# A change to a kernel

A Trainium2 kernel in Tile for eight cores. Each change is traced through the code before it is run; then its result is given, and at the end why.

## The inputs

From the reference program:

~~~python
D_MODEL = 1024
BATCH = 1
SEQ = 512
DEPTH = 1
HEAD_DIM = 64
N_HEADS_A = 8
N_HEADS_B = 8
DIL_PATTERNS = ((128, 1), (512, 4), (2048, 16))
BAND_BLOCK = 128
ROT_DIM = HEAD_DIM // 4
ROPE_THETA = 500000.0
NSA_GROUPS = 2
NSA_HPG = N_HEADS_B // NSA_GROUPS
CMP_LEN = 32
CMP_STRIDE = 16
CMP_HIDDEN = 4 * HEAD_DIM
SLC_BLOCK = 64
SLC_TOPK = 16
WIN = 512
Q_CHUNK = 128
D_FF = 2816
CONV_W = 3
ALPHA = (2 * DEPTH) ** 0.25
BETA = (8 * DEPTH) ** -0.25
LN_EPS = 1e-5
NEG = -1e30
MIX_WIDTH = (N_HEADS_A + N_HEADS_B) * HEAD_DIM
IN_SPLITS = (N_HEADS_A * HEAD_DIM,) * 3 + (N_HEADS_B * HEAD_DIM,) + (NSA_GROUPS * HEAD_DIM,) * 6 + (N_HEADS_B * 3,)
IN_WIDTH = sum(IN_SPLITS)
kernel_name = 'hybrid_dilated_nsa_convffn'
_first_inputs = setup_float32
_narrow_inputs = setup_float32
~~~

The reference program's inputs, by name, type and shape, before any split over the cores:

~~~text
x: bfloat16 [1, 512, 1024]
c: bfloat16 [1, 1024]
w_ada: bfloat16 [1, 1024, 6144]
b_ada: bfloat16 [1, 6144]
w_in: bfloat16 [1, 1024, 2840]
pe_cmp: bfloat16 [1, 32, 64]
w_ck1: bfloat16 [1, 2048, 256]
w_ck2: bfloat16 [1, 256, 64]
w_cv1: bfloat16 [1, 2048, 256]
w_cv2: bfloat16 [1, 256, 64]
w_o: bfloat16 [1, 1024, 1024]
ln1_g: bfloat16 [1, 1024]
ln1_b: bfloat16 [1, 1024]
w_up: bfloat16 [1, 1024, 5632]
conv_w: bfloat16 [1, 3, 2816]
conv_b: bfloat16 [1, 2816]
w_down: bfloat16 [1, 2816, 1024]
ln2_g: bfloat16 [1, 1024]
ln2_b: bfloat16 [1, 1024]
~~~

## The kernel

This version passes the check below.

~~~python
import contextlib
import ml_dtypes
import numpy as np
from concourse import mybir
import concourse.bass as bass
AF = mybir.ActivationFunctionType
OP = mybir.AluOpType
AX = mybir.AxisListType
BF = mybir.dt.bfloat16
F32 = mybir.dt.float32
G8 = [list(range(8))]
ALL = ("core_a", "core_b", "hbm")
NEG = -1e30
ALPHA = 2.0 ** 0.25
EPS = 1e-5
IA = 0.625
NB = 128 * 16
NF = 132
def input_shard_spec():
    return {
        "x": (None, ALL, None),
        "conv_w": (None, None, ALL),
        "conv_b": (None, ALL),
    }
def _consts():
    q = np.arange(128)[:, None]
    k = np.arange(128)[None, :]
    am = []
    for off in (0, 1, 2):
        dist = q - k + 128 * off
        ok = dist >= 0
        cnt = (ok & (dist <= 128)).astype(int) + (ok & (dist % 4 == 0)) + (ok & (dist % 16 == 0))
        am.append(np.choose(cnt, [NEG, 0.0, 8.875, 14.0625]))
    caus = np.where(q >= k, 0.0, NEG)
    cmpm = np.full((128, 4, 32), NEG)
    for t in range(4):
        cmpm[:, t, :31] = np.where(np.arange(31)[None] * 16 + 31 <= q + 128 * t, 0.0, NEG)
    eye = np.eye(128)
    mats = [eye, -eye, IA * eye, am[2], am[2], am[1], am[0], am[1].T, am[2].T, am[2].T, caus, caus.T, cmpm.reshape(128, 128)]
    mats.insert(7, am[0].T)
    cb = np.concatenate(mats, 1).astype(np.float32).astype(ml_dtypes.bfloat16)
    P2 = np.where((q % 64) == (k % 64), 0.5, 0.0).astype(np.float32)
    cb = np.concatenate([P2.view(ml_dtypes.bfloat16), cb], 1)
    inv = 1.0 / (500000.0 ** (np.arange(0, 16, 2, dtype=np.float32) / 16))
    pos = np.arange(4)[None, :, None] * 128 + np.arange(128)[:, None, None]
    ang = pos.astype(np.float32) * inv.astype(np.float32)
    cos, sin = np.cos(ang), np.sin(ang)
    cos2 = np.concatenate([cos, cos], -1).reshape(128, 64)
    sinS = np.concatenate([-sin, sin], -1).reshape(128, 64)
    valid = ((np.arange(4)[None] * 128 + np.arange(128)[:, None]) >= 31).astype(np.float32)
    cf = np.concatenate([cos2, sinS, valid], 1).astype(np.float32)
    return cb, cf
def kernel(tc, ins, outs):
    nc = tc.nc
    V, S, P, T, SP = nc.vector, nc.scalar, nc.gpsimd, nc.tensor, nc.sync
    cb_np, cf_np = _consts()
    cb_d = nc.inline_tensor(cb_np, name="kc_bf")
    cf_d = nc.inline_tensor(cf_np, name="kc_f32")
    out = outs[0][0]
    sync_dep = mybir.DependencyInfo(mybir.DependencyClass.Sync, mybir.DependencyReason.DATA)
    ET = mybir.EngineType
    with contextlib.ExitStack() as es:
        pool = es.enter_context(tc.sbuf_pool(name="sb", bufs=1))
        wk = es.enter_context(tc.sbuf_pool(name="wk", bufs=2))
        d16 = es.enter_context(tc.sbuf_pool(name="d16", bufs=3))
        b8 = es.enter_context(tc.sbuf_pool(name="b8", bufs=2))
        pp = es.enter_context(tc.psum_pool(name="ps", bufs=7))
        ppd = es.enter_context(tc.psum_pool(name="psd", bufs=1))
        def ps(shape, dt=F32):
            return pp.tile(shape, dt, name="ps", tag="ps")
        def big8(nm):
            return b8.tile([128, 8, 512], BF, name=nm, tag="big8")
        def load(eng, dst, src, after=None):
            d = eng.dma_start(out=dst, in_=src)
            if after is not None:
                tc.add_manual_dep(d.ins, after.ins.name, sync_dep, reason="bulk load behind an exchange")
            return d
        es.enter_context(tc.manual_schedule(engines={ET.PE, ET.DVE, ET.Activation, ET.SP}))
        small = ppd.tile([128, 512], F32, name="small")
        pdum = small[:, 0:384]
        psm = small[:, 400:416]
        ppe = small[:, 416:424].bitcast(BF)
        pr3 = small[:, 424:432].bitcast(BF)
        def warm(src, n):
            while n > 0:
                cols = min(n, 384)
                T.matmul(pdum[:, 0:cols], src[:, 0:128], src[:, 0:cols], start=True, stop=True)
                n -= cols
        def gather(dst_src, nm, pat, kind="repeat"):
            with tc.collective(replica_groups=G8, shared_outs=[d for d, _ in dst_src], sems=len(dst_src), stream=nm) as cc:
                incs = [cc.remote_dma_broadcast_einops(d, s, remote_sem=cc.sems[i], **{kind: pat})
                        for i, (d, s) in enumerate(dst_src)]
                for i, (d, s) in enumerate(dst_src):
                    cc.wait_inc(cc.sems[i], incs[i], acquire=[d])
        wjunk = pool.tile([128, 512], BF, name="wjunk")
        V.memset(wjunk[:], 0.03)
        epst = pool.tile([128, 2], F32, name="epst")
        V.memset(epst[:, 0:1], 0.0)
        V.memset(epst[:, 1:2], EPS)
        onesb = pool.tile([128, 128], BF, name="onesb")
        V.memset(onesb[:], 1.0)
        qk = {}
        for nm in ("qA", "kA", "qL", "kL", "qW", "kW"):
            qk[nm] = pool.tile([128, 512], BF, name=nm)
            P.memset(qk[nm][64:128], 0.0)
            if nm[0] == "k":
                P.memset(qk[nm][64:65], 1.0)
        xs = pool.tile([128, 512], BF, name="xs")
        xv = ins["x"][0].rearrange("r (h c) -> h r c", h=2)
        SP.dma_start(out=xs[0:64], in_=xv[0])
        SP.dma_start(out=xs[64:128], in_=xv[1])
        rows = pool.tile([14, 128], BF, name="rows")
        S.dma_start(out=rows[0:8], in_=ins["c"][0].rearrange("(k p) -> k p", p=128))
        pid = SP.partition_id()
        cb = pool.tile([128, NB], BF, name="cb")
        cf = pool.tile([128, NF], F32, name="cf")
        S.dma_start(out=cb[:, 0:384], in_=cb_d[:, 0:384])
        S.preload_act_table_set("natural_log_exp_and_others")
        wad = ins["w_ada"][0].rearrange("(k p) n -> p k n", p=128)
        wa1 = pool.tile([128, 8, 256], BF, name="wa1")
        SP.dma_start(out=wa1[:], in_=wad[:, :, bass.ds(pid * 256, 256)])
        wi = ins["w_in"][0].rearrange("(k p) n -> p k n", p=128)
        wins = d16.tile([128, 2, 8, 355], BF, name="wins", tag="d16")
        win, wsc = wins[:, 0], wins[:, 1]
        b2 = ins["b_ada"][0]
        SP.dma_start(out=rows[8:10], in_=b2[bass.ds(pid * 256, 256)].rearrange("(k p) -> k p", p=128))
        SP.dma_start(out=win[:, :, 0:96], in_=wi[:, :, bass.ds(pid * 96 + 2048, 96)])
        for b in range(4):
            SP.dma_start(out=win[:, :, 96 + b * 64 : 160 + b * 64], in_=wi[:, :, bass.ds(pid * 64 + b * 512, 64)])
        P2 = cb[:, 0:256].bitcast(F32)
        ck = cb[:, 256:]
        ident, negid, identA = ck[:, 0:128], ck[:, 128:256], ck[:, 256:384]
        amN, amT = ck[:, 384:896], ck[:, 896:1408]
        caus, causT = ck[:, 1408:1536], ck[:, 1536:1664]
        cmpm = ck[:, 1664:1792].rearrange("p (t n) -> p t n", t=4)
        cos2 = cf[:, 0:64].rearrange("p (t d) -> p t d", t=4)
        sinS = cf[:, 64:128].rearrange("p (t d) -> p t d", t=4)
        valid = cf[:, 128:132]
        def ln_stats(z, nm, between=None, st=None):
            mv = pool.tile([128, 2], F32, name=nm + "mv")
            pm = ps([128, 4])
            if st is None:
                st = pool.tile([128, 6], F32, name=nm + "st")
                V.bn_stats(st[:], z)
            T.matmul(pm[:, 0:2], P2, epst[:], start=True, stop=False)
            V.bn_aggr(mv[:], st[:])
            V.scalar_tensor_tensor(mv[:, 1:2], mv[:, 0:1], mv[:, 0:1], mv[:, 1:2], op0=OP.mult, op1=OP.add)
            T.matmul(pm[:, 0:2], P2, mv[:], start=False, stop=True)
            if between is not None:
                between()
            r = pool.tile([128, 4], F32, name=nm + "r")
            V.tensor_copy(r[:, 0:2], pm[:, 0:2])
            V.scalar_tensor_tensor(r[:, 2:3], r[:, 0:1], r[:, 0:1], r[:, 1:2], op0=OP.mult, op1=OP.subtract)
            S.activation(r[:, 3:4], r[:, 2:3], AF.Ln, scale=-1.0)
            S.activation(r[:, 3:4], r[:, 3:4], AF.Exp, scale=-0.5)
            return r[:, 0:1], r[:, 3:4]
        def residual(z, ys, g, ax, st):
            cs_ = [slice(c * 256, c * 256 + 256) for c in range(2)]
            for op, c in ((0, 0), (1, 0), (0, 1), (2, 0), (1, 1), (2, 1)):
                zc = z[:, cs_[c]]
                if op == 0:
                    V.tensor_tensor(zc, ys[c][:, 0:256], g[:, cs_[c]], op=OP.mult)
                elif op == 1:
                    V.tensor_tensor(zc, zc, ax[:, cs_[c]], op=OP.add)
                else:
                    V.bn_stats(st[:, c], zc)
        def transposed(src, nm, scale=None):
            pt = [[ps([128, 128], BF) for _ in range(2)] for _ in range(2)]
            for h in range(2):
                for c in range(4):
                    T.transpose(pt[h][c // 2][:, c % 2 * 64 : c % 2 * 64 + 64], src[h * 64 : h * 64 + 64, c * 128 : c * 128 + 128],
                                ident[h * 64 : h * 64 + 64, h * 64 : h * 64 + 64])
            snd = pool.tile([128, 2, 4, 64], BF, name=nm + "snd")
            dst = big8(nm)
            last = []
            for h in range(2):
                for c in range(4):
                    kt = h * 4 + c
                    src_ = pt[h][c // 2][:, c % 2 * 64 : c % 2 * 64 + 64]
                    if scale is None:
                        if c % 2 == 0:
                            last.append((V.tensor_copy if c == 0 else S.copy)(
                                snd[:, h, c : c + 2].rearrange("p a b -> p (a b)"), pt[h][c // 2][:]))
                        continue
                    a, b = scale[0][:, kt : kt + 1], scale[1][:, kt : kt + 1]
                    if c < 2:
                        last.append(V.tensor_scalar(snd[:, h, c], src_, a, b, op0=OP.mult, op1=OP.add))
                    else:
                        last.append(S.activation(snd[:, h, c], src_, AF.Identity, bias=b, scale=a))
            gather([(dst[:, 4 * h : 4 * h + 4].rearrange("p k (r s) -> p k r s", r=8), snd[:, h]) for h in range(2)],
                   nm, "R p k s -> S p k R s")
            return dst, last
        mod = pool.tile([128, 48], F32, name="mod")
        def ada(w, n, boff, toff, nm):
            pm = ps([128, n])
            for i in range(n):
                for k in range(8):
                    T.matmul(pm[:, i : i + 1], w[:, k, i * 128 : i * 128 + 128], cs[:, k : k + 1], start=k == 0, stop=k == 7)
            my = pool.tile([128, n], F32, name=nm)
            V.tensor_tensor(my[:], pm[:], cT[:, boff : boff + n], op=OP.add)
            dst = mod[:, toff : toff + 8 * n]
            gather([(dst.rearrange("p (r n) -> p r n", n=n), my[:])], nm, "R p n -> S p R n")
        warm(wjunk, 4096)
        pr = ps([128, 16], BF)
        T.transpose(pr[:, 0:8], rows[0:8], ident[0:8, 0:8])
        cT = pool.tile([128, 14], F32, name="cT")
        ce = pool.tile([128, 8], F32, name="ce")
        cs = pool.tile([128, 8], BF, name="cs")
        def silu():
            V.tensor_copy(cT[:, 0:8], pr[:, 0:8])
            V.tensor_scalar(ce[:], cT[:, 0:8], -40.0, None, op0=OP.max)
            S.activation(ce[:], ce[:], AF.Exp, scale=-1.0)
            S.activation(ce[:], ce[:], AF.Ln, bias=1.0)
            S.activation(ce[:], ce[:], AF.Exp, scale=-1.0)
            V.tensor_tensor(cs[:], cT[:, 0:8], ce[:], op=OP.mult)
        mu, rs = ln_stats(xs[:], "l0", silu)
        warm(wjunk, 1536)
        xn = pool.tile([128, 512], BF, name="xn")
        V.tensor_scalar(xn[:], xs[:], mu, rs, op0=OP.subtract, op1=OP.mult)
        pr2 = ps([128, 16], BF)
        T.transpose(pr2[:, 0:10], rows[0:10], ident[0:10, 0:10])
        V.tensor_copy(cT[:, 8:10], pr2[:, 8:10])
        ada(wa1, 2, 8, 0, "ada1")
        uT, ev_u = transposed(xn, "uT")
        warm(wjunk, 5632)
        SP.dma_start(out=rows[10:14], in_=b2[bass.ds(pid * 512 + 2048, 512)].rearrange("(k p) -> k p", p=128))
        load(SP, win[:, :, 352:355], wi[:, :, bass.ds(pid * 3 + 2816, 3)], ev_u[-1])
        load(SP, cb[:, 384:], cb_d[:, 384:], ev_u[-1])
        SP.dma_start(out=cf[:], in_=cf_d[:, :])
        pet = pool.tile([16, 128], BF, name="pet")
        SP.dma_start(out=pet[:], in_=ins["pe_cmp"][0].rearrange("(a l) d -> a (l d)", l=2))
        sc1 = pool.tile([128, 8], F32, name="sc1")
        V.tensor_scalar(sc1[:], mod[:, 8:16], 1.0, None, op0=OP.add)
        sh1 = pool.tile([128, 8], BF, name="sh1")
        V.tensor_copy(sh1[:], mod[:, 0:8])
        brow = pool.tile([128, 355], BF, name="brow")
        P.memset(brow[:], 0.0)
        def fold_scale(lo, hi):
            for k in range(8):
                V.tensor_scalar(wsc[:, k, lo:hi], win[:, k, lo:hi], sc1[:, k : k + 1], None, op0=OP.mult)
        def fold_bias(lo, hi):
            pb = ps([1, 512])
            for k in range(8):
                T.matmul(pb[:, lo:hi], sh1[:, k : k + 1], win[:, k, lo:hi], start=k == 0, stop=k == 7)
            V.tensor_copy(brow[0:1, lo:hi], pb[:, lo:hi])
        def project(lo, hi, outs_, per):
            for h in range(2):
                for t in range(4):
                    for k in range(4 * h, 4 * h + 4):
                        T.matmul(outs_[t], uT[:, k, t * 128 : t * 128 + 128], wsc[:, k, lo:hi],
                                 start=k == 0 and t % per == 0, stop=False)
            for t in range(4):
                T.matmul(outs_[t], onesb[:], brow[:, lo:hi], start=False, stop=t % per == per - 1)
        nat = pool.tile([128, 4, 352], BF, name="nat")
        kvall = pool.tile([128, 4, 768], BF, name="kvall")
        fold_scale(0, 96)
        fold_bias(0, 96)
        fold_scale(96, 352)
        fold_bias(96, 352)
        pj = [ps([128, 2, 96]) for _ in range(2)]
        project(0, 96, [pj[t // 2][:, t % 2] for t in range(4)], 2)
        S.copy(nat[:, 0:2, 256:352], pj[0][:])
        ev_kv = S.copy(nat[:, 2:4, 256:352], pj[1][:])
        warm(wjunk, 1024)
        V.tensor_tensor(wsc[:, :, 352:355], win[:, :, 352:355], sc1[:].unsqueeze(2).to_broadcast([128, 8, 3]), op=OP.mult)
        for k in range(8):
            T.matmul(psm[0:1, 0:3], sh1[:, k : k + 1], win[:, k, 352:355], start=k == 0, stop=k == 7)
        V.tensor_copy(brow[0:1, 352:355], psm[0:1, 0:3])
        gather([(kvall[:].rearrange("p t (r f) -> p t r f", r=8), nat[:, :, 256:352])], "kv", "R p t f -> S p t R f")
        wcs = d16.tile([128, 2, 16, 256], BF, name="wcs", tag="d16")
        wc = {"ck": wcs[:, 0], "cv": wcs[:, 1]}
        for n1 in ("ck", "cv"):
            src = ins["w_%s1" % n1][0].rearrange("(k p) n -> p k n", p=128)
            for i in range(2):
                load(SP, wc[n1][:, 8 * i : 8 * i + 8], src[:, 8 * i : 8 * i + 8], ev_kv)
            wc[n1 + "2"] = pool.tile([128, 2, 64], BF, name="w2" + n1)
            load(SP, wc[n1 + "2"][:], ins["w_%s2" % n1][0].rearrange("(k p) n -> p k n", p=128), ev_kv)
        wa2 = big8("wa2")
        for i in range(2):
            load(SP, wa2[:, :, i * 256 : i * 256 + 256], wad[:, :, bass.ds(pid * 512 + 2048 + i * 256, 256)], ev_kv)
        wo = pool.tile([128, 8, 1024], BF, name="wo")
        for i in range(2):
            for hh in range(2):
                load(SP, wo[hh * 64 : hh * 64 + 64, 4 * i : 4 * i + 4],
                     ins["w_o"][0][hh * 512 + i * 256 : hh * 512 + i * 256 + 256].rearrange("(k p) n -> p k n", p=64), ev_kv)
        crow = pool.tile([4, 384], BF, name="crow")
        SP.dma_start(out=crow[0:3, 0:352], in_=ins["conv_w"][0])
        SP.dma_start(out=crow[3:4, 0:352], in_=ins["conv_b"][0:1])
        wup = pool.tile([128, 8, 704], BF, name="wup")
        wu = ins["w_up"][0].rearrange("(k p) n -> p k n", p=128)
        for at, off, n in ((0, 0, 352), (352, 2816 + 320, 32), (384, 2816, 320)):
            for kk in range(2):
                load(SP, wup[:, 4 * kk : 4 * kk + 4, at : at + n],
                     wu[:, 4 * kk : 4 * kk + 4, bass.ds(pid * 352 + off, n)], ev_kv)
        lnv = pool.tile([128, 4, 512], BF, name="lnv")
        for i, n1 in enumerate(("ln1_g", "ln1_b", "ln2_g", "ln2_b")):
            for hh in range(2):
                load(SP, lnv[hh * 64 : hh * 64 + 64, i], ins[n1][0:1, hh * 512 : hh * 512 + 512].partition_broadcast(64), ev_kv)
        wdn = [d16.tile([128, 8, 1024], BF, name="wdn%d" % t, tag="d16") for t in range(3)]
        wd = ins["w_down"][0].rearrange("(r f) n -> f r n", r=8)
        def load_down(pieces, after):
            for t, i in pieces:
                fs = 128 if t < 2 else 96
                load(SP, wdn[t][:fs, 2 * i : 2 * i + 2], wd[t * 128 : t * 128 + fs, 2 * i : 2 * i + 2], after)
        def rope(eng, tv, n, nm, t0=0):
            nt = tv.shape[1]
            a = pool.tile([128, nt, n, 16], F32, name=nm + "a")
            b = pool.tile([128, nt, n, 16], F32, name=nm + "b")
            cc_ = cos2[:, t0 : t0 + nt].unsqueeze(2).to_broadcast([128, nt, n, 16])
            ss_ = sinS[:, t0 : t0 + nt].unsqueeze(2).to_broadcast([128, nt, n, 16])
            eng.tensor_tensor(a[:], tv, cc_, op=OP.mult)
            eng.tensor_tensor(b[:, :, :, 0:8], tv[:, :, :, 8:16], ss_[:, :, :, 0:8], op=OP.mult)
            eng.tensor_tensor(b[:, :, :, 8:16], tv[:, :, :, 0:8], ss_[:, :, :, 8:16], op=OP.mult)
            eng.tensor_tensor(tv, a[:], b[:], op=OP.add)
        nat4 = nat[:, :, 0:256].rearrange("p t (b d) -> p t b d", d=64)
        def vaug(eng, src, nm):
            v = pool.tile([128, 4, 65], BF, name=nm)
            P.memset(v[:, :, 64:65], 1.0)
            eng.tensor_copy(v[:, :, 0:64], src)
            return v
        def tpose2(a, b=None):
            pt = ps([128, 2, 512], BF)
            for n, srcs in enumerate((a, b)):
                for t in range(4 if srcs is not None else 0):
                    T.transpose(pt[0:64, n, t * 128 : t * 128 + 128], srcs(t), ident)
            return pt[:, 0], pt[:, 1]
        class Head:
            def __init__(self, q, k, v, mask, maskT, nm):
                self.q, self.k, self.v, self.mask, self.maskT = q, k, v, mask, maskT
                self.mx = pool.tile([128, 4], BF, name=nm + "mx")
                self.pT = pool.tile([128, 4, 512], BF, name=nm + "pT")
            def maxima(self, i):
                n = (i + 1) * 128
                s1 = ps([128, 512])
                T.matmul(s1[:, 0:n], self.q[:, i * 128 : i * 128 + 128], self.k[:, 0:n], start=True, stop=False)
                self.mask(s1, i)
                V.reduce_max(self.mx[:, i : i + 1], s1[:, 0:n], axis=AX.X)
            def shift(self):
                m1 = ps([128, 4, 128])
                for i in range(4):
                    T.matmul(m1[64:65, i], self.mx[:, i : i + 1], negid, start=True, stop=True)
                S.copy(self.q[64:65], m1[64:65].rearrange("p a b -> p (a b)"))
            def weights(self, j):
                n = 512 - j * 128
                s2 = ps([128, 512])
                T.matmul(s2[:, 0:n], self.k[:, j * 128 : j * 128 + 128], self.q[:, j * 128 :], start=True, stop=False)
                self.maskT(s2, j)
                S.activation(self.pT[:, j, 0:n], s2[:, 0:n], AF.Exp, scale=0.125)
            def values(self):
                o = ps([128, 4, 65])
                for i in range(4):
                    for j in range(i + 1):
                        T.matmul(o[:, i], self.pT[:, j, (i - j) * 128 : (i - j) * 128 + 128], self.v[:, j], start=j == 0, stop=j == i)
                return o
        def a_mask(s, i):
            T.matmul(s[:, 0 : (i + 1) * 128], identA, amN[:, (3 - i) * 128 :], start=False, stop=True)
        def a_maskT(s, j):
            T.matmul(s[:, 0 : 512 - j * 128], identA, amT[:, 0 : 512 - j * 128], start=False, stop=True)
        def c_mask(s, i):
            T.matmul(s[:, i * 128 : i * 128 + 128], ident, caus, start=False, stop=True)
        def c_maskT(s, j):
            T.matmul(s[:, 0:128], ident, causT, start=False, stop=True)
        vsel = V.partition_id() // 4
        kvb = kvall[:].rearrange("p t (b x) -> p t b x", b=6)
        kvo = pool.tile([128, 4, 4, 64], BF, name="kvo")
        comb = pool.tile([128, 4, 128], BF, name="comb")
        pj = [ps([128, 2, 256]) for _ in range(2)]
        pj = [ps([128, 259]) for _ in range(4)]
        for t in range(4):
            for k in range(8):
                T.matmul(pj[t][:], uT[:, k, t * 128 : t * 128 + 128], wsc[:, k, 96:355], start=k == 0, stop=False)
            T.matmul(pj[t][:], onesb[:], brow[:, 96:355], start=False, stop=True)
            if t < 2:
                S.copy(nat[:, t, 0:256], pj[t][:, 0:256])
        rope(P, nat4[:, 0:2, 0:2, 0:16], 2, "rq0", 0)
        rope(P, nat4[:, 0:2, 3:4, 0:16], 1, "rb0", 0)
        T.transpose(ppe[:], pet[:], ident[0:16, 0:16])
        T.transpose(pr3[:, 0:14], rows[:], ident[0:14, 0:14])
        for j, b in enumerate((0, 2, 4, 1)):
            V.tensor_copy(kvo[:, :, j], kvb[:, :, b, bass.ds(vsel * 64, 64)])
        rope(V, kvo[:, :, 0:3, 0:16], 3, "rk")
        V.tensor_copy(nat[:, 2, 0:256], pj[2][:, 0:256])
        vs_ = vaug(V, kvb[:, :, 3, bass.ds(vsel * 64, 64)], "vs")
        vw_ = vaug(V, kvb[:, :, 5, bass.ds(vsel * 64, 64)], "vw")
        S.copy(nat[:, 3, 0:256], pj[3][:, 0:256])
        gate = pool.tile([128, 4, 3], F32, name="gate")
        for t in range(4):
            S.copy(gate[:, t], pj[t][:, 256:259])
        P.tensor_scalar(gate[:], gate[:], -40.0, None, op0=OP.max)
        S.copy(cT[:, 10:14], pr3[:, 10:14])
        pes = pool.tile([128, 16], BF, name="pes")
        S.copy(pes[:], ppe[:])
        cts = [pool.tile([128, 2, 8, 32], BF, name="ct%d" % a) for a in range(2)]
        for a in range(2):
            S.copy(cts[a][:, :, :, 31], pes[:].rearrange("p (h j) -> p h j", h=2))
        rope(V, nat4[:, 2:4, 0:2, 0:16], 2, "rq1", 2)
        rope(P, nat4[:, 2:4, 3:4, 0:16], 1, "rb1", 2)
        va = vaug(P, nat4[:, :, 2], "va")
        pts = ps([128, 2, 512], BF)
        for a, j in enumerate((0, 3)):
            for hh in range(2):
                for t in range(4):
                    T.transpose(pts[hh * 64 : hh * 64 + 64, a, t * 128 : t * 128 + 128], kvo[:, t, j], ident)
        def block_copies(eng, a):
            ptv = pts[:, a].rearrange("p (m j e) -> p j m e", m=32, e=2)
            for h in range(2):
                for e, rows_ in enumerate((slice(0, 64), slice(64, 128))):
                    eng(cts[a][rows_, h, :, 0:31], ptv[rows_, :, h : h + 31, e])
        ptL, ptW = tpose2(lambda t: kvo[:, t, 1], lambda t: kvo[:, t, 2])
        pq, _ = tpose2(lambda t: nat4[:, t, 0])
        pk, _ = tpose2(lambda t: nat4[:, t, 1])
        warm(wjunk, 384)
        V.tensor_copy(qk["kL"][0:64], ptL[0:64])
        V.tensor_copy(qk["qA"][0:64], pq[0:64])
        S.copy(qk["kA"][0:64], pk[0:64])
        V.tensor_copy(qk["kW"][0:64], ptW[0:64])
        for a in range(2):
            block_copies(S.copy, a)
        hA = Head(qk["qA"], qk["kA"], va, a_mask, a_maskT, "A")
        hL = Head(qk["qL"], qk["kL"], vs_, c_mask, c_maskT, "L")
        hW = Head(qk["qW"], qk["kW"], vw_, c_mask, c_maskT, "W")
        pq, _ = tpose2(lambda t: nat4[:, t, 3])
        V.tensor_copy(qk["qL"][0:64], pq[0:64])
        P.tensor_copy(qk["qW"][0:64], qk["qL"][0:64])
        for i in (3, 2, 1, 0):
            hA.maxima(i)
        for i in (3, 2):
            hL.maxima(i)
        hA.shift()
        for i in (1, 0):
            hL.maxima(i)
        hW.maxima(3)
        ph = ps([128, 4, 64])
        def hidden(a, n1):
            for m in range(2):
                w = wc[n1][:, :, m * 128 : m * 128 + 128]
                for k in range(16):
                    T.matmul(ph[:, 2 * a + m, 0:32], w[:, k], cts[a][:, k // 8, k % 8], start=k == 0, stop=k == 15)
        for i in (3, 2):
            hA.weights(i)
        hW.maxima(2)
        hidden(0, "ck")
        hL.shift()
        for i in (1, 0):
            hW.maxima(i)
        hidden(1, "cv")
        hW.shift()
        for i in (1, 0):
            hA.weights(i)
        pbs = pool.tile([128, 4], F32, name="pbs")
        V.tensor_copy(pbs[:], ph[:, :, 31])
        ha = pool.tile([128, 4, 31], F32, name="ha")
        V.tensor_tensor(ha[:], ph[:, :, 0:31], pbs[:].unsqueeze(2).to_broadcast([128, 4, 31]), op=OP.add)
        hz = pool.tile([128, 4, 31], F32, name="hz")
        hf, zf = ha[:].rearrange("p a b -> p (a b)"), hz[:].rearrange("p a b -> p (a b)")
        V.tensor_tensor(zf, hf, hf, op=OP.mult)
        V.scalar_tensor_tensor(zf, zf, 1.0 / 0.044715, hf, op0=OP.add, op1=OP.mult)
        c2 = 2.0 * 0.7978845608028654 * 0.044715
        V.tensor_scalar(zf, zf, -40.0 / c2, None, op0=OP.max)
        S.activation(zf, zf, AF.Exp, scale=-c2)
        S.activation(zf, zf, AF.Ln, bias=1.0)
        S.activation(zf, zf, AF.Exp, scale=-1.0)
        hT = pool.tile([128, 4, 31], BF, name="hT")
        V.tensor_tensor(hT[:].rearrange("p a b -> p (a b)"), hf, zf, op=OP.mult)
        for i in (3, 2, 1, 0):
            hL.weights(i)
        ada(wa2, 4, 10, 16, "ada2")
        warm(wjunk, 512)
        pkv = ps([128, 128])
        for m in range(2):
            T.matmul(pkv[0:64, 0:31], wc["ck2"][:, m], hT[:, m], start=m == 0, stop=m == 1)
        for m in range(2):
            T.matmul(pkv[0:31, 64:128], hT[:, 2 + m], wc["cv2"][:, m], start=m == 0, stop=m == 1)
        kcc = pool.tile([128, 32], BF, name="kcc")
        P.memset(kcc[:], 0.0)
        vcc = pool.tile([32, 65], BF, name="vcc")
        P.memset(vcc[:, 64:65], 1.0)
        V.tensor_copy(kcc[0:64, 0:31], pkv[0:64, 0:31])
        V.tensor_copy(vcc[0:31, 0:64], pkv[0:31, 64:128])
        warm(wjunk, 640)
        S.activation(gate[:], gate[:], AF.Exp, scale=-1.0)
        S.activation(gate[:], gate[:], AF.Ln, bias=1.0)
        S.activation(gate[:], gate[:], AF.Exp, scale=-1.0)
        s1 = ps([128, 4, 32])
        T.matmul(s1[:].rearrange("p a b -> p (a b)"), ident, cmpm[:].rearrange("p a b -> p (a b)"), start=True, stop=False)
        for i in range(4):
            T.matmul(s1[:, i], qk["qL"][:, i * 128 : i * 128 + 128], kcc[:], start=False, stop=i == 3)
        oA = hA.values()
        s2 = ps([128, 512])
        T.matmul(s2[0:31], kcc[:, 0:31], qk["qL"][:], start=True, stop=False)
        for i in range(4):
            T.matmul(s2[0:31, i * 128 : i * 128 + 128], cmpm[:, i, 0:31], ident, start=False, stop=False)
        for i in (3, 2, 1, 0):
            hW.weights(i)
        mxc = pool.tile([128, 4], F32, name="mxc")
        V.reduce_max(mxc[:], s1[:, :, 0:31], axis=AX.X)
        dgc = pool.tile([128, 4, 128], BF, name="dgc")
        for i in range(4):
            (V if i < 3 else P).tensor_scalar(dgc[:, i], negid, mxc[:, i : i + 1], None, op0=OP.mult)
        V.tensor_tensor(gate[:, :, 0], gate[:, :, 0], valid, op=OP.mult)
        rd = pool.tile([128, 4], F32, name="rdA")
        V.reciprocal(rd[:], oA[:, :, 64])
        V.tensor_tensor(comb[:, :, 0:64], oA[:, :, 0:64], rd[:].unsqueeze(2).to_broadcast([128, 4, 64]), op=OP.mult)
        T.matmul(s2[0:31], onesb[:, 0:31], dgc[:].rearrange("p a b -> p (a b)"), start=False, stop=True)
        pTc = pool.tile([32, 512], BF, name="pTc")
        oL = hL.values()
        S.activation(pTc[0:31], s2[0:31], AF.Exp, scale=0.125)
        oW = hW.values()
        o3 = ps([128, 4, 65])
        for i in range(4):
            T.matmul(o3[:, i], pTc[0:31, i * 128 : i * 128 + 128], vcc[0:31], start=True, stop=True)
        acc = pool.tile([128, 3, 4, 64], F32, name="acc")
        def gate_weight(o, gi):
            w = pool.tile([128, 4], F32, name="gw%d" % gi)
            V.reciprocal(w[:], o[:, :, 64])
            V.tensor_tensor(w[:], w[:], gate[:, :, gi], op=OP.mult)
            return w
        def gated(o, w, src, dst):
            for t in range(4):
                V.scalar_tensor_tensor(dst[:, t], o[:, t, 0:64], w[:, t : t + 1], src[:, t], op0=OP.mult, op1=OP.add)
        wl = gate_weight(oL, 1)
        V.tensor_tensor(acc[:, 0], oL[:, :, 0:64], wl[:].unsqueeze(2).to_broadcast([128, 4, 64]), op=OP.mult)
        ww = gate_weight(oW, 2)
        w3 = gate_weight(o3, 0)
        for t in range(4):
            S.activation(acc[:, 2, t], o3[:, t, 0:64], AF.Copy, scale=w3[:, t : t + 1])
        gated(oW, ww, acc[:, 0], acc[:, 1])
        for t in (0, 2):
            V.tensor_tensor(comb[:, t : t + 2, 64:128], acc[:, 1, t : t + 2], acc[:, 2, t : t + 2], op=OP.add)
        modb = pool.tile([128, 48], BF, name="modb")
        P.tensor_copy(modb[:, 16:48], mod[:, 16:48])
        gb = pool.tile([128, 2, 512], F32, name="gb")
        for i, off in enumerate((16, 40)):
            pgb = ps([128, 512])
            for k in range(8):
                h, c = divmod(k, 4)
                T.matmul(pgb[h * 64 : h * 64 + 64, c * 128 : c * 128 + 128],
                         modb[:, off + k : off + k + 1].to_broadcast([128, 64]), ident, start=True, stop=True)
            S.copy(gb[:, i], pgb[:])
        warm(wjunk, 1152)
        pt = ps([128, 512], BF)
        for t in range(4):
            T.transpose(pt[:, t * 128 : t * 128 + 128], comb[:, t], ident)
        osnd = pool.tile([128, 8, 64], BF, name="osnd")
        ev_o = V.tensor_copy(osnd[:].rearrange("p a b -> p (a b)"), pt[:])
        oT = pool.tile([128, 8, 64], BF, name="oT")
        gather([(oT[:], osnd[:])], "oT", "R p S f -> S p R f", "rearrange")
        ax = pool.tile([128, 512], F32, name="ax")
        P.tensor_scalar(ax[:], xs[:], ALPHA, None, op0=OP.mult)
        sc2 = pool.tile([128, 8], F32, name="sc2")
        P.tensor_scalar(sc2[:], mod[:, 32:40], 1.0, None, op0=OP.add)
        cw = pool.tile([128, 3, 4], F32, name="cw")
        for t in range(3):
            fs = 128 if t < 2 else 96
            pc = ps([128, 4], BF)
            T.transpose(pc[:fs], crow[:, t * 128 : t * 128 + fs], ident[0:4, 0:4])
            V.tensor_copy(cw[:fs, t], pc[:fs])
        load_down([(0, i) for i in range(4)] + [(1, i) for i in range(2)], ev_o)
        warm(osnd[:].rearrange("p a b -> p (a b)"), 1152)
        ys = [ps([128, 256]) for _ in range(2)]
        for c in range(2):
            for r in range(8):
                for h in range(2):
                    o = h * 512 + c * 256
                    T.matmul(ys[c][h * 64 : h * 64 + 64], oT[:, r], wo[:, r, o : o + 256], start=r == 0, stop=r == 7)
        z = pool.tile([128, 512], F32, name="z1")
        st = pool.tile([128, 2, 6], F32, name="l1st")
        residual(z, ys, gb[:, 0], ax, st)
        warm(oT[:].rearrange("p a b -> p (a b)"), 2048)
        mu, rs = ln_stats(None, "l1", st=st)
        warm(oT[:].rearrange("p a b -> p (a b)"), 2304)
        x1 = pool.tile([128, 512], F32, name="x1")
        V.scalar_tensor_tensor(x1[:], z[:], mu, lnv[:, 0], op0=OP.subtract, op1=OP.mult)
        V.scalar_tensor_tensor(x1[:], x1[:], rs, lnv[:, 1], op0=OP.mult, op1=OP.add)
        mu, rs = ln_stats(x1[:], "l2")
        warm(oT[:].rearrange("p a b -> p (a b)"), 1920)
        xn2 = pool.tile([128, 512], BF, name="xn2")
        V.tensor_scalar(xn2[:], x1[:], mu, rs, op0=OP.subtract, op1=OP.mult)
        ax1 = pool.tile([128, 512], F32, name="ax1")
        P.tensor_scalar(ax1[:], x1[:], ALPHA, None, op0=OP.mult)
        u2, ev_u2 = transposed(xn2, "u2", (sc2, mod[:, 24:32]))
        load_down([(1, 2), (1, 3)] + [(2, i) for i in range(4)], ev_u2[-1])
        S.preload_act_table_set("gelu_apprx_tanh_and_others")
        warm(xn2, 3456)
        FS = (128, 128, 96)
        pgs = [ps([128, 512]) for _ in range(3)]
        pvs = [ps([128, 512]) for _ in range(3)]
        y2 = ps([128, 512])
        def up(dst, at, ks=range(8)):
            for k in ks:
                T.matmul(dst, wup[:, k, at : at + dst.shape[0]], u2[:, k], start=k == 0, stop=k == 7)
        gls, hrs = [], []
        for t in range(3):
            fs = FS[t]
            pg = pgs[t]
            if t == 0:
                for ks in (range(4), range(4, 8)):
                    for tt in (0, 1):
                        up(pgs[tt][:], tt * 128, ks)
            elif t == 2:
                up(pg[:], t * 128)
            cv = wk.tile([128, 512], F32, name="cv")
            S.activation(cv[:fs], pg[:fs], AF.Identity, bias=cw[:fs, t, 3:4], scale=cw[:fs, t, 2:3])
            V.scalar_tensor_tensor(cv[:fs, 1:], pg[:fs, 0:511], cw[:fs, t, 1:2], cv[:fs, 1:], op0=OP.mult, op1=OP.add)
            V.scalar_tensor_tensor(cv[:fs, 2:], pg[:fs, 0:510], cw[:fs, t, 0:1], cv[:fs, 2:], op0=OP.mult, op1=OP.add)
            gl = pool.tile([128, 512], BF, name="gl%d" % t)
            S.activation(gl[:fs], cv[:fs], AF.Gelu_apprx_tanh)
            gls.append(gl)
        for t in range(3):
            fs = FS[t]
            hs = pool.tile([128, 8, 64], BF, name="hs%d" % t)
            hf_ = hs[:].rearrange("p a b -> p (a b)")
            if t < 2:
                up(pvs[t][:], 384 + t * 128)
                V.tensor_tensor(hf_, gls[t][:], pvs[t][:], op=OP.mult)
            else:
                V.tensor_tensor(hf_[64:96], gls[t][64:96], pgs[2][96:128], op=OP.mult)
                for k in range(8):
                    for h in range(2):
                        T.matmul(pvs[t][h * 64 : h * 64 + 64, 0:256], wup[:, k, 640:704], u2[:, k, h * 256 : h * 256 + 256],
                                 start=k == 0, stop=k == 7)
                for h in range(2):
                    c = slice(h * 256, h * 256 + 256)
                    V.tensor_tensor(hf_[0:64, c], gls[t][0:64, c], pvs[t][h * 64 : h * 64 + 64, 0:256], op=OP.mult)
            hr = pool.tile([128, 8, 64], BF, name="hr%d" % t)
            gather([(hr[:fs], hs[:fs])], "hr%d" % t, "R p S f -> S p R f", "rearrange")
            hrs.append(hr)
        S.preload_act_table_set("natural_log_exp_and_others")
        y2b = ps([128, 512])
        y2s = (y2, y2b)
        for t in range(3):
            fs = FS[t]
            for c in range(2):
                for r in range(8):
                    for h in range(2):
                        o = h * 512 + c * 256
                        T.matmul(y2s[c][h * 64 : h * 64 + 64, 0:256], hrs[t][:fs, r], wdn[t][:fs, r, o : o + 256],
                                 start=t == 0 and r == 0, stop=t == 2 and r == 7)
        z2 = pool.tile([128, 512], F32, name="z2")
        st = pool.tile([128, 2, 6], F32, name="l3st")
        residual(z2, y2s, gb[:, 1], ax1, st)
        mu, rs = ln_stats(None, "l3", st=st)
        res = pool.tile([128, 2, 256], BF, name="res")
        fin = [pool.tile([128, 8, 256], BF, name="fin%d" % c) for c in range(2)]
        for c in range(2):
            cs_ = slice(c * 256, c * 256 + 256)
            V.scalar_tensor_tensor(z2[:, cs_], z2[:, cs_], mu, lnv[:, 2, cs_], op0=OP.subtract, op1=OP.mult)
            V.scalar_tensor_tensor(res[:, c], z2[:, cs_], rs, lnv[:, 3, cs_], op0=OP.mult, op1=OP.add)
            gather([(fin[c][:], res[:, c])], "fin%d" % c, "R p f -> S p R f")
        ov = out.rearrange("(R r) (h c) -> h r R c", r=64, h=2)
        for c in range(2):
            cs_ = slice(c * 256, c * 256 + 256)
            SP.dma_start(out=ov[0, :, :, cs_], in_=fin[c][0:64])
            S.dma_start(out=ov[1, :, :, cs_], in_=fin[c][64:128])
~~~

## The check

Each version is built for the chip and then run in the instruction-level simulator with its race detector on. The run must end, and the outputs must be finite and agree with the reference within bounds. A version can fail by a data race, a semaphore race, a deadlock, NaN or inf, wrong values, a read of memory that it has not written, or a refusal by the build. The simulator fills memory that was never written with NaN and refuses most reads of bytes that still belong to an earlier tile. Tile gives a tile its slot at its first write; tiles of one tag take their slots in the order in which the code first writes them, while other ready work may be reordered; a deadlock over slots is found when the kernel is built.

## Change 1, to the kernel above

~~~diff
--- before.py
+++ after.py
@@ -149,8 +149,8 @@
             if between is not None:
                 between()
             r = pool.tile([128, 4], F32, name=nm + "r")
-            V.tensor_copy(r[:, 0:2], pm[:, 0:2])
-            V.scalar_tensor_tensor(r[:, 2:3], r[:, 0:1], r[:, 0:1], r[:, 1:2], op0=OP.mult, op1=OP.subtract)
+            V.scalar_tensor_tensor(r[:, 2:3], pm[:, 0:1], pm[:, 0:1], pm[:, 1:2], op0=OP.mult, op1=OP.subtract)
+            V.tensor_copy(r[:, 0:1], pm[:, 0:1])
             S.activation(r[:, 3:4], r[:, 2:3], AF.Ln, scale=-1.0)
             S.activation(r[:, 3:4], r[:, 3:4], AF.Exp, scale=-0.5)
             return r[:, 0:1], r[:, 3:4]
@@ -590,6 +590,11 @@
             for k in ks:
                 T.matmul(dst, wup[:, k, at : at + dst.shape[0]], u2[:, k], start=k == 0, stop=k == 7)
         gls, hrs = [], []
+        cvs = []
+        def gelu(t):
+            gl = pool.tile([128, 512], BF, name="gl%d" % t)
+            S.activation(gl[: FS[t]], cvs[t][: FS[t]], AF.Gelu_apprx_tanh)
+            gls.append(gl)
         for t in range(3):
             fs = FS[t]
             pg = pgs[t]
@@ -603,9 +608,10 @@
             S.activation(cv[:fs], pg[:fs], AF.Identity, bias=cw[:fs, t, 3:4], scale=cw[:fs, t, 2:3])
             V.scalar_tensor_tensor(cv[:fs, 1:], pg[:fs, 0:511], cw[:fs, t, 1:2], cv[:fs, 1:], op0=OP.mult, op1=OP.add)
             V.scalar_tensor_tensor(cv[:fs, 2:], pg[:fs, 0:510], cw[:fs, t, 0:1], cv[:fs, 2:], op0=OP.mult, op1=OP.add)
-            gl = pool.tile([128, 512], BF, name="gl%d" % t)
-            S.activation(gl[:fs], cv[:fs], AF.Gelu_apprx_tanh)
-            gls.append(gl)
+            cvs.append(cv)
+            if t > 0:
+                gelu(t - 1)
+        gelu(2)
         for t in range(3):
             fs = FS[t]
             hs = pool.tile([128, 8, 64], BF, name="hs%d" % t)
~~~

### Trace

1. Hunk 1, in `ln_stats`: the copy of `pm[:, 0:2]` into `r[:, 0:2]` is removed. The `scalar_tensor_tensor` now takes in0, pointer scalar and in1 from `pm`, a PSUM tile of pool `ps`, shape [128, 4]. A new copy of `pm[:, 0:1]` into `r[:, 0:1]` follows it.
Hunk 2: list `cvs` and function `gelu(t)` are added; the function creates `gl%d` in `pool` (bufs=1).
Hunk 3: the gelu of trip t is issued one trip later, after the `cv` work of t+1, and `gelu(2)` after the loop. It touches tag `cv` of pool `wk` (bufs=2).

2. Hunk 1, bytes of `r`. Is a column of `r` read that nobody wrote? The readers are the Ln on `r[:, 2:3]`, the Exp on `r[:, 3:4]`, and the returned `r[:, 0:1]` and `r[:, 3:4]`. Column 2 is written by the new `scalar_tensor_tensor`, column 3 by the Ln, column 0 by the new copy. Column 1 is no longer written, and its only reader was the old in1. No unwritten read arises.

3. Hunk 1, bytes of `pm`. Two matmuls write columns 0 and 1: `T.matmul(pm[:, 0:2], P2, epst[:], start=True, stop=False)` and then `T.matmul(pm[:, 0:2], P2, mv[:], start=False, stop=True)`. Both precede the new reads in the code, and the reads are tracked accesses of the tile, so the VectorE reads depend on the second matmul. The slot cannot pass on before the later copy, itself an accessor of the tile. With `l0`, `silu()` still comes between, and it touches other tiles only. No race is seen here.

4. Hunk 1, operand legality. The changed line is `V.scalar_tensor_tensor(r[:, 2:3], pm[:, 0:1], pm[:, 0:1], pm[:, 1:2], op0=OP.mult, op1=OP.subtract)`. In0 is `pm[:, 0:1]`, a tensor input in PSUM. The second is a [128, 1] pointer scalar. In1 is `pm[:, 1:2]`, again a tensor input in PSUM. Is that allowed? The Trainium skill's page "PSUM — Partial Sum Buffer" says that a VectorE instruction may have only one tensor input from PSUM, and that pointer scalars are outside the count. Removing the scalar leaves in0 and in1: two. The rule is broken. Both being one column wide does not make in1 a scalar, since it sits in the tensor position.

5. Consequence if the instruction got through. The same page says that the chip reads the second input as zeros, without an error. Then `r[:, 2:3]` is mean² − 0, which is nonnegative. The Ln has `scale=-1.0`, so its argument is −mean², a negative number or zero, instead of variance + EPS. The result would be NaN or inf in `rs`, then in `xn`. This is met on the first call, `ln_stats(xs[:], "l0", silu)`, and again at `l2`, `l1` and `l3`. Whether the builder or only the silicon meets the rule first is not printed; it is an operand rule visible from the instruction alone at build time, since both memory spaces are static.

6. Comparison with other VectorE lines, to see that the count is read correctly. `residual` uses `ys[c]` in PSUM with `g` in SBUF; `gated` uses `o` in PSUM with `src` in SBUF; the conv lines use `pg` in PSUM with `cv` in SBUF. Each has one PSUM tensor input. The removed copy to `r[:, 0:2]` was what put the statistics in SBUF before the two-tensor operation.

7. Hunks 2 and 3, slots of `cv`. Trip 0 writes cv0 into one slot and appends it, with no gelu. Trip 1 writes cv1 into the other, then calls `gelu(0)`. Trip 2 writes cv2, which needs cv0's slot. Can it deadlock? On ScalarE the order is Identity 0, Identity 1, gelu 0, Identity 2, gelu 1, gelu 2. The last accessor of cv0 is gelu 0, ahead of Identity 2, and it waits only on VectorE's two adds for cv0. cv1 has its own slot until gelu 1. The ring closes without a cycle.

8. Names and order of `gls`. `gelu` uses `FS`, bound before it, and `cvs[t]`, appended before each call. Appends occur as 0, 1, 2, so `gls[t]` in the later loop is the right tile, and `gelu(2)` runs before that loop. Rows `[: FS[t]]` equal the old `[:fs]`; for t=2 rows 0 to 95 are written, and rows 0:64 and 64:96 are read. This part holds.

9. Weighing: the gelu delay is sound. The fault is the statistics line with in0 and in1 both in PSUM, certain on every schedule and first met at `l0`. An illegal static operand is expected to be refused at the build; failing that, zeros for in1 would lead to NaN through the Ln. The forecast is a refusal by the build, with NaN as the second possibility.

Verdict before the run: the build refuses it (chance of passing: 8 in 100).

### Result

The version was refused by the build.

~~~text
ValueError: I-189: both tensor inputs of this Vector instruction are in PSUM, and the engine takes the second as zeros. Copy one of them to SBUF first
I-189 was traced at kernel.py:175
~~~

## Trying a fix

Step 4 found it: I-189, traced at kernel.py:175, fits in0 `pm[:, 0:1]` and in1 `pm[:, 1:2]`. Both terms after in0 are per-partition [128, 1] values, so `tensor_scalar` can take them as pointer scalars, leaving one PSUM tensor and the changed order.

~~~diff
--- before.py
+++ after.py
@@ -150,5 +150,5 @@
                 between()
             r = pool.tile([128, 4], F32, name=nm + "r")
-            V.scalar_tensor_tensor(r[:, 2:3], pm[:, 0:1], pm[:, 0:1], pm[:, 1:2], op0=OP.mult, op1=OP.subtract)
+            V.tensor_scalar(r[:, 2:3], pm[:, 0:1], pm[:, 0:1], pm[:, 1:2], op0=OP.mult, op1=OP.subtract)
             V.tensor_copy(r[:, 0:1], pm[:, 0:1])
             S.activation(r[:, 3:4], r[:, 2:3], AF.Ln, scale=-1.0)
~~~

`tensor_scalar` computes the same mean² minus (mean square + EPS), so the Ln still gets a positive argument. Its two pointer scalars share the dtype F32 and do not count as PSUM tensor inputs. The new risk is a refusal of pointer scalars in PSUM for this call, which no printed passing line uses. The delayed gelu keeps two live `cv` slots, with gelu 0 ahead of Identity 2. A pass is expected. Chance of passing: 88 in 100.

The patched version passed the check.

The run confirms that the three-operand form with two pointer scalars builds and gives values within bounds; the patched version was not run on a chip. The patch cures the fault for the check. It gives up no part of the change: the `scalar_tensor_tensor` becomes a `tensor_scalar`, which still reads PSUM directly and stays ahead of the copy of the mean. The delayed gelu passed along with it, untested alone. The code shows no other place to mend.

## Why change 1 failed

The deciding rule stands in the PSUM page of the Trainium skill: a VectorE instruction may take at most one tensor input from PSUM, and pointer scalars are not counted. Before the change, `V.tensor_copy(r[:, 0:2], pm[:, 0:2])` moved both statistics to SBUF, and the same arithmetic then read only `r`.

On a chip. The build refuses this version, so no program exists and nothing reaches a chip.

The trace in hindsight. The forecast was right, and step 4 decided it. Step 5 left open whether the builder checks this rule, and step 9 expected that it would; the refusal settles that doubt. The NaN path of step 5 was not run. Step 7 holds for the gelu delay with two slots of `cv`: on ScalarE the order is Identity 0, Identity 1, gelu 0, Identity 2, gelu 1, gelu 2. The patched version keeps that delay and passed, so the first fault hid no second one that the check finds.

To carry over. When an edit makes a VectorE instruction read PSUM, for example by dropping a PSUM-to-SBUF copy, sort its operands into tensor inputs and pointer scalars and allow only one PSUM tensor input. A [128, 1] width does not turn in1 of `scalar_tensor_tensor` into a scalar.
